# A change to a kernel

A Trainium2 kernel in Tile for eight cores. Each change is traced through the code before it is run; then its result is given, and at the end why.

## The inputs

From the reference program:

~~~python
D_MODEL = 1024
BATCH = 1
SEQ = 2048
DEPTH = 2
HEAD_DIM = 64
ATTN_W = D_MODEL // 2
N_Q_HEADS = ATTN_W // HEAD_DIM
N_KV_HEADS = N_Q_HEADS // 4
GQA_GROUP = N_Q_HEADS // N_KV_HEADS
KV_W = N_KV_HEADS * HEAD_DIM
CONV_W = D_MODEL // 4
CONV_HEADS = CONV_W // HEAD_DIM
CONV_K = 3
FFT_W = D_MODEL // 4
FFT_GROUP_DIM = 64
FFT_GROUPS = FFT_W // FFT_GROUP_DIM
MIX_W = ATTN_W + CONV_W + FFT_W
IN_SIZES = (ATTN_W, KV_W, KV_W, ATTN_W, CONV_W, CONV_W, CONV_W, CONV_W, FFT_W, FFT_W)
IN_W = sum(IN_SIZES)
GRID_W = 64
ROPE_THETA = 10000.0
ROPE_HALF = HEAD_DIM // 2
Q_BLOCK = 128
RMS_EPS = 1e-6
LN_EPS = 1e-5
DEEPNORM_ALPHA = (2 * DEPTH) ** 0.25
DEEPNORM_BETA = (8 * DEPTH) ** -0.25
ADA_SCALE = 0.1
kernel_name = "hybrid_parallel_heads_deepnorm_encoder"
_drawn_inputs = setup_float32
def setup_float32(seed: int = 0) -> dict:
    key = jax.random.key(0)
    ks = jax.random.split(key, 12)
    f32 = jnp.float32
    x = jax.random.normal(ks[0], (BATCH, SEQ, D_MODEL), f32)
    c = jax.random.normal(ks[1], (BATCH, D_MODEL), f32)
    w_ada = jax.random.normal(ks[2], (DEPTH, D_MODEL, 3 * D_MODEL), f32) * (D_MODEL ** -0.5) * ADA_SCALE
    b_ada = jax.random.normal(ks[3], (DEPTH, 3 * D_MODEL), f32) * 0.01
    w_in = jax.random.normal(ks[4], (DEPTH, D_MODEL, IN_W), f32) * (D_MODEL ** -0.5)
    q_gain = 1.0 + 0.05 * jax.random.normal(ks[5], (DEPTH, HEAD_DIM), f32)
    k_gain = 1.0 + 0.05 * jax.random.normal(ks[6], (DEPTH, HEAD_DIM), f32)
    conv_w = jax.random.normal(ks[7], (DEPTH, CONV_K, CONV_W), f32) * (CONV_K ** -0.5)
    f_mix = jax.random.normal(ks[8], (DEPTH, FFT_GROUPS, FFT_GROUP_DIM, FFT_GROUP_DIM), f32) * (FFT_GROUP_DIM ** -0.5)
    w_out = jax.random.normal(ks[9], (DEPTH, MIX_W, D_MODEL), f32) * (MIX_W ** -0.5) * DEEPNORM_BETA
    ln_g = 1.0 + 0.05 * jax.random.normal(ks[10], (DEPTH, D_MODEL), f32)
    ln_b = 0.01 * jax.random.normal(ks[11], (DEPTH, D_MODEL), f32)
    return {"x": x, "c": c, "w_ada": w_ada, "b_ada": b_ada, "w_in": w_in,
            "q_gain": q_gain, "k_gain": k_gain, "conv_w": conv_w, "f_mix": f_mix,
            "w_out": w_out, "ln_g": ln_g, "ln_b": ln_b}
def setup_float32(seed=0):
    import zlib
    import numpy as np
    out = dict(_drawn_inputs(seed))
    spreads = {}
    factors = {'b_ada': 8.0, 'q_gain': 8.0, 'k_gain': 8.0, 'ln_b': 3.952}
    for name, (base, spread) in spreads.items():
        noise = np.random.default_rng([zlib.crc32(name.encode()), seed]).standard_normal(out[name].shape)
        drawn = base * np.exp(spread * noise) if base else spread * noise
        out[name] = __import__('jax').numpy.asarray(drawn.astype(out[name].dtype))
    for name, factor in factors.items():
        out[name] = (out[name] * factor).astype(out[name].dtype)
    return out
def setup_inputs():
    return {k: jnp.asarray(v).astype(jnp.bfloat16) for k, v in setup_float32(0).items()}
~~~

## The kernel

This version passes the check below. Lines that stand in the diff are not repeated here, as marked.

~~~python
import numpy as np
import ml_dtypes
import concourse.bass as bass
from concourse import mybir
BF = mybir.dt.bfloat16
F16 = mybir.dt.float16
F32 = mybir.dt.float32
ALU = mybir.AluOpType
ACTF = mybir.ActivationFunctionType
AX = mybir.AxisListType
G8 = [list(range(8))]
SEQ, D = 2048, 1024
ALPHA = float(4 ** 0.25)
def input_shard_spec():
    eight = ("core_a", "core_b", "hbm")
    return {"x": (None, eight, None), "w_ada": (None, None, eight)}
def _tables():
    inv = 1.0 / (10000.0 ** (np.arange(0, 32, 2, dtype=np.float64) / 32))
    s = np.arange(SEQ)
    ra = (s // 64)[:, None] * inv
    ca = (s % 64)[:, None] * inv
    cos = np.concatenate([np.cos(ra), np.cos(ra), np.cos(ca), np.cos(ca)], 1)
    sin = np.concatenate([-np.sin(ra), np.sin(ra), -np.sin(ca), np.sin(ca)], 1)
    rope = np.stack([cos, sin], 1).reshape(8, 2, 128, 2, 64).transpose(0, 2, 1, 3, 4)
    rope = np.ascontiguousarray(rope.reshape(8, 128, 256)).astype(np.float32)
    n = np.arange(SEQ)
    dft = np.empty((8, 128, 16, 512), np.float32)
    for r in range(8):
        k = np.arange(256) + 256 * r
        ang = 2 * np.pi * ((n[:, None] * k[None, :]) % SEQ) / SEQ
        m = np.concatenate([np.cos(ang), np.sin(ang)], 1) / np.sqrt(SEQ)
        dft[r] = m.reshape(16, 128, 512).transpose(1, 0, 2)
    dft = dft.reshape(8, 128, 16 * 512).astype(ml_dtypes.bfloat16)
    c = np.arange(64)
    ang = 2 * np.pi * ((c[:, None] * c[None, :]) % 64) / 64
    chan = np.zeros((2, 128, 128), np.float32)
    for i in range(2):
        sl = slice(64 * i, 64 * i + 64)
        chan[0, sl, sl] = np.cos(ang) / 8 * 0.5
        chan[1, sl, sl] = -np.sin(ang) / 8 * 0.5
    chan = np.ascontiguousarray(chan.transpose(1, 0, 2)).reshape(128, 256).astype(ml_dtypes.bfloat16)
    mask = np.zeros((8, 128, 2, 8), np.float32)
    for r in range(8):
        if r > 0:
            mask[r, :, 0, r - 1] = 1
        if r < 7:
            mask[r, :, 1, r + 1] = 1
    mask = mask.reshape(8, 128, 16)
    ident = np.eye(128, dtype=np.float32)
    return rope, dft, chan, mask, ident
def kernel(tc, ins, outs):
    nc = tc.nc
    out = outs[0]
    rope_np, dft_np, chan_np, mask_np, ident_np = _tables()
    rope_d = nc.inline_tensor(rope_np, name="c_rope")
    dft_d = nc.inline_tensor(dft_np, name="c_dft")
    chan_d = nc.inline_tensor(chan_np, name="c_chan")
    mask_d = nc.inline_tensor(mask_np, name="c_mask")
    idb_d = nc.inline_tensor(ident_np.astype(ml_dtypes.bfloat16), name="c_idb")
    idh_d = nc.inline_tensor(ident_np.astype(np.float16), name="c_idh")
    pid = nc.sync.partition_id()
# ... lines 62 to 73 stand in the diff
        idb = cst.tile([128, 128], BF, name="idb")
        idh = cst.tile([128, 128], F16, name="idh")
        bc = cst.tile([60, 128], BF, name="bc")
# ... lines 77 to 83 stand in the diff
        chan = cst.tile([128, 2, 128], BF, name="chan")
# ... lines 85 to 149 stand in the diff
            nc.gpsimd.tensor_tensor(out=dst, in0=v[:, 0:n], in1=mhalf[:, 0:n], op=ALU.pow)
        def ln_norm(dst, src):
            st = wk.tile([128, 2, 6], F32, tag="st", name="st", bufs=4)
            mv = wk.tile([128, 2], F32, tag="mv", name="mv", bufs=4)
            rs = wk.tile([128, 1], F32, tag="rs", name="rs", bufs=4)
            for i in range(2):
                nc.vector.bn_stats(out=st[:, i, :], in_=src[:, i * 512:(i + 1) * 512])
            nc.vector.bn_aggr(out=mv[:], in_=st[:])
            rstd_of(rs[:], mv[:, 1:2], 1.0, 1e-5, 1)
            nc.vector.tensor_scalar(out=dst, in0=src, scalar1=mv[:, 0:1], scalar2=rs[:, 0:1], op0=ALU.subtract, op1=ALU.mult)
        for l in range(2):
            def wcols(j, a, b):
# ... lines 162 to 199 stand in the diff
                rs = wk.tile([128, 8], F32, tag="rsq", name="rsq")[:, 0:nh]
                xn_ = wk.tile([128, 8, 64], F16, tag="xnq", name="xnq")[:, 0:nh, :]
                t1 = wk.tile([128, 8, 64], F16, tag="t1", name="t1")[:, 0:nh, :]
                t2 = wk.tile([128, 8, 64], F16, tag="t2", name="t2")[:, 0:nh, :]
                nc.scalar.activation(sq, src, ACTF.Square)
                nc.vector.tensor_reduce(out=ss, in_=sq, axis=AX.X, op=ALU.add)
                rstd_of(rs, ss, 1.0 / 64, 1e-6, nh)
                nc.vector.tensor_tensor(out=xn_, in0=src, in1=rs.unsqueeze(2).to_broadcast([128, nh, 64]), op=ALU.mult)
                ct = tab[:, rt, i, 0, :].unsqueeze(1).to_broadcast([128, nh, 64])
                nc.vector.tensor_tensor(out=t1, in0=xn_, in1=ct, op=ALU.mult)
# ... lines 210 to 221 stand in the diff
            VU = cst.tile([128, 8, 776], BF, name="VU")
            em = cst.tile([128, 2, 2], BF, name="em")
# ... lines 224 to 254 stand in the diff
                i3 = cc.remote_dma_broadcast_einops(EA[:].rearrange("p r a b -> p r (a b)"), em[:].rearrange("p a b -> p (a b)"), remote_sem=cc.sems[2], repeat="R p f -> S p R f")
                cc.wait_inc(cc.sems[0], i1, acquire=[KA[:]])
                cc.wait_inc(cc.sems[1], i2, acquire=[VU[:]])
                cc.wait_inc(cc.sems[2], i3, acquire=[EA[:]])
            VA = VU[:, :, 0:264].rearrange("p r (t g f) -> p r t g f", t=2, g=2)
            UA = VU[:, :, 264:776].rearrange("p r (t f) -> p r t f", t=2)
            KAf = KA[:].rearrange("p r f -> p (r f)")
# ... lines 262 to 423 stand in the diff
                    cc.wait_inc(cc.sems[0], i1, acquire=[ya_[:]])
                nc.sync.dma_start(out=out[0].rearrange("(r t p) f -> t p r f", p=128, t=2)[rt][:, :, n * 512:(n + 1) * 512], in_=ya_[:])
~~~

## The check

Each version is built for the chip and then run in the instruction-level simulator with its race detector on. The run must end, and the outputs must be finite and agree with the reference within bounds. A version can fail by a data race, a semaphore race, a deadlock, NaN or inf, wrong values, a read of memory that it has not written, or a refusal by the build. The simulator fills memory that was never written with NaN and refuses most reads of bytes that still belong to an earlier tile. Tile gives a tile its slot at its first write; tiles of one tag take their slots in the order in which the code first writes them, while other ready work may be reordered; a deadlock over slots is found when the kernel is built.

## Change 1, to the kernel above

~~~diff
--- before.py
+++ after.py
@@ -62,12 +62,15 @@
     with (
         tc.sbuf_pool(name="cst", bufs=1) as cst,
         tc.sbuf_pool(name="wk", bufs=2) as wk,
-        tc.psum_pool(name="pm", bufs=3) as pm_,
+        tc.psum_pool(name="pm", bufs=2) as pm_,
+        tc.psum_pool(name="psm", bufs=1) as sm_,
         tc.psum_pool(name="ps", bufs=2) as ps_,
         tc.psum_pool(name="po", bufs=1) as po_,
     ):
-        def mm(dtype=F32, shape=(128, 512)):
+        def mm(dtype=F32, shape=(128, 2, 512)):
             return pm_.tile(list(shape), dtype, tag="mm", name="mm")
+        def sm(dtype=F32, shape=(128, 512)):
+            return sm_.tile(list(shape), dtype, tag="sm", name="sm")
         xs = [cst.tile([128, D], BF, name=f"x0_{rt}") for rt in range(2)]
         cT = cst.tile([128, 8], BF, name="cT")
         wada = [cst.tile([128, 8, 384], BF, name=f"wada{l}", tag="wada") for l in range(2)]
@@ -77,7 +80,7 @@
         rope = cst.tile([128, 2, 2, 64], F32, name="rope")
         mask = cst.tile([128, 2, 8], F32, name="mask")
         gains = cst.tile([128, 2, 2, 64], BF, name="gains")
-        COLS = [(512, 768), (2304, 2560), (1280, 2048), (0, 512), (768, 1280), (2048, 2304), (2560, 2816)]
+        COLS = [(512, 768), (2304, 2560), (1280, 1536), (1792, 2048), (0, 512), (768, 1280), (2048, 2304), (2560, 2816), (1536, 1792)]
         win = [[cst.tile([128, 8, b - a], BF, name=f"win{l}_{i}", tag=f"win{i}") for i, (a, b) in enumerate(COLS)] for l in range(2)]
         wout = [cst.tile([128, 8, D], BF, name=f"wout{l}", tag="wout") for l in range(2)]
         dft = cst.tile([128, 16, 512], BF, name="dft")
@@ -85,65 +88,79 @@
         fm = cst.tile([128, 2, 2, 128], BF, name="fm")
         lng = [cst.tile([128, D], BF, name=f"lng{l}", tag="lng") for l in range(2)]
         lnb = [cst.tile([128, D], BF, name=f"lnb{l}", tag="lnb") for l in range(2)]
-        ld = nc.sync.dma_start
+        lds = []
+        SYNC = mybir.DependencyInfo(mybir.DependencyClass.Sync, mybir.DependencyReason.DATA)
+        def ld(out, in_, **kw):
+            d = nc.sync.dma_start(out=out, in_=in_, **kw)
+            if len(lds) >= 3:
+                tc.add_manual_dep(d.ins, lds[-3].ins.name, SYNC, reason="keep the DMA queues short")
+            lds.append(d)
+            return d
+        lda = nc.scalar.dma_start
+        lda(out=cT[:], in_=ins["c"].rearrange("o (j p) -> p (o j)", p=128), allow_slow_non_contiguous=True)
+        lda(out=idb[:], in_=idb_d[:, :])
+        lda(out=bc[0:48, :], in_=ins["b_ada"].rearrange("l (t p) -> (l t) p", p=128))
+        lda(out=bc[48:60, :], in_=ins["conv_w"].rearrange("l j (t p) -> (l j t) p", p=128))
+        lda(out=idh[:], in_=idh_d[:, :])
+        ld(out=wada[0][:], in_=ins["w_ada"][0].rearrange("(j p) n -> p j n", p=128))
         for rt in range(2):
             ld(out=xs[rt][:], in_=ins["x"][0, rt * 128:(rt + 1) * 128, :])
-        ld(out=cT[:], in_=ins["c"].rearrange("o (j p) -> p (o j)", p=128), allow_slow_non_contiguous=True)
-        ld(out=wada[0][:], in_=ins["w_ada"][0].rearrange("(j p) n -> p j n", p=128))
-        ld(out=idb[:], in_=idb_d[:, :])
-        ld(out=bc[0:48, :], in_=ins["b_ada"].rearrange("l (t p) -> (l t) p", p=128))
-        ld(out=bc[48:60, :], in_=ins["conv_w"].rearrange("l j (t p) -> (l j t) p", p=128))
         wv = [ins["w_in"][l].rearrange("(j p) n -> p j n", p=128) for l in range(2)]
         def load_w(l, idx):
             for i in idx:
                 a, b = COLS[i]
                 ld(out=win[l][i][:], in_=wv[l][:, :, a:b])
+        ld(out=rope[:].rearrange("p a b c -> p (a b c)"), in_=rope_d[bass.ds(pid, 1), :, :].rearrange("o p f -> p (o f)"))
         load_w(0, [0, 1])
-        ld(out=rope[:].rearrange("p a b c -> p (a b c)"), in_=rope_d[bass.ds(pid, 1), :, :].rearrange("o p f -> p (o f)"))
-        ld(out=idh[:], in_=idh_d[:, :])
         for l in range(2):
             for i, nm in enumerate(("q_gain", "k_gain")):
-                nc.gpsimd.dma_start(out=gains[:, l, i, :], in_=ins[nm][l:l + 1, :].partition_broadcast(128).rearrange("p o f -> p (o f)"))
-        load_w(0, [2, 3])
+                lda(out=gains[:, l, i, :], in_=ins[nm][l:l + 1, :].partition_broadcast(128).rearrange("p o f -> p (o f)"))
+        load_w(0, [2, 3, 4])
         ld(out=mask[:].rearrange("p a b -> p (a b)"), in_=mask_d[bass.ds(pid, 1), :, :].rearrange("o p f -> p (o f)"))
-        load_w(0, [4, 5, 6])
-        ld(out=wada[1][:], in_=ins["w_ada"][1].rearrange("(j p) n -> p j n", p=128))
+        load_w(0, [5, 6, 7, 8])
         ld(out=chan[:].rearrange("p a b -> p (a b)"), in_=chan_d[:, :])
         nc.gpsimd.memset(fm[:], 0.0)
         for l in range(2):
             for g in range(4):
                 po = 64 * (g % 2)
                 ld(out=fm[po:po + 64, l, g // 2, po:po + 64], in_=ins["f_mix"][l, g])
-        ld(out=dft[:].rearrange("p a b -> p (a b)"), in_=dft_d[bass.ds(pid, 1), :, :].rearrange("o p f -> p (o f)"))
-        for l in range(2):
-            ld(out=wout[l][:], in_=ins["w_out"][l].rearrange("(j p) n -> p j n", p=128))
+        dftv = dft_d[bass.ds(pid, 1), :, :].rearrange("o p f -> p (o f)").rearrange("p (a b) -> p a b", b=512)
+        for i in range(4):
+            ld(out=dft[:, 4 * i:4 * i + 4, :], in_=dftv[:, 4 * i:4 * i + 4, :])
+        ld(out=wada[1][:], in_=ins["w_ada"][1].rearrange("(j p) n -> p j n", p=128))
+        def load_out(l):
+            for i in range(2):
+                ld(out=wout[l][:, 4 * i:4 * i + 4, :], in_=ins["w_out"][l, 512 * i:512 * i + 512, :].rearrange("(j p) n -> p j n", p=128))
             ld(out=lng[l][:], in_=ins["ln_g"][l:l + 1, :].partition_broadcast(128).rearrange("p o f -> p (o f)"))
             ld(out=lnb[l][:], in_=ins["ln_b"][l:l + 1, :].partition_broadcast(128).rearrange("p o f -> p (o f)"))
-        load_w(1, range(7))
+        load_out(0)
+        load_w(1, range(9))
+        load_out(1)
         mhalf = cst.tile([128, 16], F32, name="mhalf")
-        nc.gpsimd.memset(mhalf[:], -0.5)
+        nc.vector.memset(mhalf[:], -0.5)
         ones = cst.tile([128, 128], BF, name="ones")
         nc.vector.memset(ones[:], 1.0)
         modm = cst.tile([128, 2, 3], F32, name="modm")
-        moda = cst.tile([128, 8, 2, 3], F32, name="moda")
-        mod = cst.tile([128, 2, 24], F32, name="mod")
+        moda = [cst.tile([128, 8, 3], F32, name=f"moda{l}") for l in range(2)]
+        mod = [cst.tile([128, 24], F32, name=f"mod{l}") for l in range(2)]
         bct = cst.tile([128, 60], F32, name="bct")
-        pbt = mm(BF, (128, 60))
-        nc.tensor.transpose(pbt[:, :], bc[:, :], idb[0:60, 0:60])
-        nc.vector.tensor_copy(bct[:], pbt[:])
-        for l in range(2):
-            pmod = mm(F32, (128, 3))
+        def modulation(l):
+            pmod = sm(F32, (128, 3))
             for t in range(3):
                 for j in range(8):
                     nc.tensor.matmul(pmod[:, t:t + 1], wada[l][:, j, t * 128:(t + 1) * 128], cT[:, j:j + 1],
                                      start=(j == 0), stop=(j == 7))
-            nc.vector.tensor_copy(modm[:, l, :], pmod[:])
-            with tc.collective(replica_groups=G8, shared_outs=[moda[:]], sems=1) as cc:
-                i1 = cc.remote_dma_broadcast_einops(moda[:, :, l, :], modm[:, l, :], remote_sem=cc.sems[0], repeat="R p f -> S p R f")
-                cc.wait_inc(cc.sems[0], i1, acquire=[moda[:]])
-            nc.vector.tensor_tensor(out=mod[:, l, :].rearrange("p (r t) -> p r t", t=3), in0=moda[:, :, l, :],
+            nc.scalar.copy(modm[:, l, :], pmod[:])
+            with tc.collective(replica_groups=G8, shared_outs=[moda[l][:]], sems=1) as cc:
+                i1 = cc.remote_dma_broadcast_einops(moda[l][:], modm[:, l, :], remote_sem=cc.sems[0], repeat="R p f -> S p R f")
+                cc.wait_inc(cc.sems[0], i1, acquire=[moda[l][:]])
+            nc.vector.tensor_tensor(out=mod[l][:].rearrange("p (r t) -> p r t", t=3), in0=moda[l][:],
                                     in1=bct[:, l * 24:(l + 1) * 24].rearrange("p (r t) -> p r t", t=3), op=ALU.add)
-            nc.vector.tensor_scalar(out=mod[:, l, 8:16], in0=mod[:, l, 8:16], scalar1=1.0, scalar2=None, op0=ALU.add)
+            nc.vector.tensor_scalar(out=mod[l][:, 8:16], in0=mod[l][:, 8:16], scalar1=1.0, scalar2=None, op0=ALU.add)
+        pbt = sm(BF, (128, 60))
+        nc.tensor.transpose(pbt[:, :], bc[:, :], idb[0:60, 0:60])
+        nc.scalar.copy(bct[:], pbt[:])
+        modulation(0)
         def rstd_of(dst, src, scale, eps, n):
             v = wk.tile([128, 16], F32, tag="ve", name="ve", bufs=4)
             nc.vector.tensor_scalar(out=v[:, 0:n], in0=src, scalar1=scale, scalar2=eps, op0=ALU.mult, op1=ALU.add)
@@ -162,38 +179,24 @@
                 for i, (c, d) in enumerate(COLS):
                     if c <= a and b <= d:
                         return win[l][i][:, j, a - c:b - c]
-            hT = cst.tile([128, 8, 256], BF, name="hT")
-            for rt in range(2):
-                xn = wk.tile([128, D], BF, tag="xn", name="xn")
-                ln_norm(xn[:], xs[rt][:])
-                pt = mm(BF, (128, 8, 128))
-                for j in range(8):
-                    nc.tensor.transpose(pt[:, j, :], xn[:, j * 128:(j + 1) * 128], idb[:])
-                for j in range(8):
-                    o = hT[:, j, rt * 128:(rt + 1) * 128]
-                    if j % 2 == 0:
-                        nc.scalar.activation(o, pt[:, j, :], ACTF.Identity, bias=mod[:, l, j:j + 1], scale=mod[:, l, 8 + j:9 + j])
-                    else:
-                        nc.vector.tensor_scalar(out=o, in0=pt[:, j, :], scalar1=mod[:, l, 8 + j:9 + j], scalar2=mod[:, l, j:j + 1],
-                                                op0=ALU.mult, op1=ALU.add)
-            def proj_rows(ps, rt, a, b):
-                for j in range(8):
-                    nc.tensor.matmul(ps, hT[:, j, rt * 128:(rt + 1) * 128], wcols(j, a, b), start=(j == 0), stop=(j == 7))
-            def proj_cols(ps, a):
-                for j in range(8):
-                    nc.tensor.matmul(ps, wcols(j, a, a + 128), hT[:, j, :], start=(j == 0), stop=(j == 7))
-            tab = cst.tile([128, 2, 2, 2, 64], F16, name="tab")
+            tab = cst.tile([128, 2, 2, 2, 64], F16, name="tab", tag="tab", bufs=2)
             for rt in range(2):
                 for i in range(2):
                     sc = 0.125 if i == 0 else 1.0
                     nc.vector.scalar_tensor_tensor(out=tab[:, rt, i, 0, :], in0=rope[:, rt, 0, :], scalar=sc, in1=gains[:, l, i, :],
                                                    op0=ALU.mult, op1=ALU.mult)
-                    gsw = gains[:, l, i, :].rearrange("p (h s f) -> p h s f", h=2, s=2)
+                    gsw = gains[:, l, i, :].rearrange("p (h s f) -> p h s f", h=2, s=2)[:, :, ::-1, :]
                     tv = tab[:, rt, i, 1, :].rearrange("p (h s f) -> p h s f", h=2, s=2)
                     rv = rope[:, rt, 1, :].rearrange("p (h s f) -> p h s f", h=2, s=2)
-                    for s in range(2):
-                        nc.vector.scalar_tensor_tensor(out=tv[:, :, s, :], in0=rv[:, :, s, :], scalar=sc, in1=gsw[:, :, 1 - s, :],
-                                                       op0=ALU.mult, op1=ALU.mult)
+                    for h in range(2):
+                        nc.vector.scalar_tensor_tensor(out=tv[:, h], in0=rv[:, h], scalar=sc, in1=gsw[:, h], op0=ALU.mult, op1=ALU.mult)
+            hT = cst.tile([128, 8, 256], F16, name="hT")
+            def proj_rows(ps, rt, a, b):
+                for j in range(8):
+                    nc.tensor.matmul(ps, hT[:, j, rt * 128:(rt + 1) * 128], wcols(j, a, b), start=(j == 0), stop=(j == 7))
+            def proj_cols(ps, a):
+                for j in range(8):
+                    nc.tensor.matmul(ps, wcols(j, a, a + 128), hT[:, j, :], start=(j == 0), stop=(j == 7))
             def norm_rope(dst, src, rt, i, nh):
                 sq = wk.tile([128, 8, 64], F32, tag="sq", name="sq")[:, 0:nh, :]
                 ss = wk.tile([128, 8], F32, tag="ss", name="ss")[:, 0:nh]
@@ -210,12 +213,10 @@
                 xv = xn_.rearrange("p n (h s f) -> p n h s f", h=2, s=2)
                 t2v = t2.rearrange("p n (h s f) -> p n h s f", h=2, s=2)
                 sv = tab[:, rt, i, 1, :].rearrange("p (h s f) -> p h s f", h=2, s=2)
-                for s in range(2):
-                    for h in range(2):
-                        nc.vector.tensor_tensor(out=t2v[:, :, h, s, :], in0=xv[:, :, h, 1 - s, :],
-                                                in1=sv[:, h, s, :].unsqueeze(1).to_broadcast([128, nh, 16]), op=ALU.mult)
+                for h in range(2):
+                    nc.vector.tensor_tensor(out=t2v[:, :, h], in0=xv[:, :, h, ::-1, :],
+                                            in1=sv[:, h].unsqueeze(1).to_broadcast([128, nh, 2, 16]), op=ALU.mult)
                 nc.vector.tensor_tensor(out=dst, in0=t1, in1=t2, op=ALU.add)
-            kr = wk.tile([128, 2, 2, 64], F16, tag="kr", name="kr", bufs=1)
             km = cst.tile([128, 256], F16, name="km")
             KA = cst.tile([128, 8, 256], F16, name="KA")
             vu = cst.tile([128, 776], BF, name="vu")
@@ -224,31 +225,39 @@
             EA = cst.tile([128, 8, 2, 2], BF, name="EA")
             vm = vu[:, 0:264].rearrange("p (t g f) -> p t g f", t=2, g=2)
             um = vu[:, 264:776].rearrange("p (t f) -> p t f", t=2)
-            nc.vector.memset(vm[:, :, :, 64:66], 2.0)
-            pkv = mm(F32, (128, 2, 256))
+            nc.gpsimd.memset(vm[:, :, :, 64:66], 2.0)
             for rt in range(2):
-                proj_rows(pkv[:, rt, :], rt, 512, 768)
-            pk = mm(F16, (128, 256))
-            for rt in range(2):
-                norm_rope(kr[:, rt, :, :], pkv[:, rt, 0:128].rearrange("p (g f) -> p g f", g=2), rt, 1, 2)
-            nc.scalar.copy(vm[:, :, :, 0:64], pkv[:, :, 128:256].rearrange("p t (g f) -> p t g f", g=2))
-            for rt in range(2):
-                nc.tensor.transpose(pk[:, rt * 128:(rt + 1) * 128], kr[:, rt, :, :].rearrange("p g f -> p (g f)"), idh[:])
-            nc.vector.tensor_copy(km[:], pk[:])
-            pu = mm(F32, (128, 2, 256))
-            for rt in range(2):
-                proj_rows(pu[:, rt, :], rt, 2304, 2560)
-            nc.scalar.copy(um, pu[:])
+                xn = wk.tile([128, D], F16, tag="xn", name="xn")
+                ln_norm(xn[:], xs[rt][:])
+                pt = mm(F16, (128, 8, 128))
+                for j in range(8):
+                    nc.tensor.transpose(pt[:, j, :], xn[:, j * 128:(j + 1) * 128], idh[:])
+                for j in range(8):
+                    o = hT[:, j, rt * 128:(rt + 1) * 128]
+                    if j % 2 == 0:
+                        nc.scalar.activation(o, pt[:, j, :], ACTF.Identity, bias=mod[l][:, j:j + 1], scale=mod[l][:, 8 + j:9 + j])
+                    else:
+                        nc.vector.tensor_scalar(out=o, in0=pt[:, j, :], scalar1=mod[l][:, 8 + j:9 + j], scalar2=mod[l][:, j:j + 1],
+                                                op0=ALU.mult, op1=ALU.add)
+                pkv = mm(F32, (128, 512))
+                proj_rows(pkv[:, 0:256], rt, 512, 768)
+                kr = wk.tile([128, 2, 64], F16, tag="kr", name="kr")
+                norm_rope(kr[:], pkv[:, 0:128].rearrange("p (g f) -> p g f", g=2), rt, 1, 2)
+                nc.scalar.copy(vm[:, rt, :, 0:64], pkv[:, 128:256].rearrange("p (g f) -> p g f", g=2))
+                pk = sm(F16, (128, 128))
+                nc.tensor.transpose(pk[:], kr[:].rearrange("p g f -> p (g f)"), idh[:])
+                nc.scalar.copy(km[:, rt * 128:(rt + 1) * 128], pk[:])
+                proj_rows(pkv[:, 256:512], rt, 2304, 2560)
+                nc.scalar.copy(um[:, rt, :], pkv[:, 256:512])
             text = cst.tile([128, 2, 258], F32, name="text")
-            for ct in range(2):
-                pcu = mm(F32, (128, 256))
-                proj_cols(pcu[:], 1280 + ct * 128)
-                cu = wk.tile([128, 256], F32, tag="cu", name="cu")
-                nc.scalar.copy(cu[:], pcu[:])
-                pcc = mm(F32, (128, 256))
-                proj_cols(pcc[:], 1792 + ct * 128)
-                nc.vector.tensor_tensor(out=text[:, ct, 1:257], in0=pcc[:], in1=cu[:], op=ALU.mult)
-                nc.vector.tensor_copy(em[:, ct, :], text[:, ct, 1:257:255])
+            pc = mm(F32, (128, 2, 2, 256))
+            for i, base in enumerate((1280, 1792)):
+                for ct in range(2):
+                    proj_cols(pc[:, i, ct, :], base + ct * 128)
+            cu = wk.tile([128, 2, 256], F32, tag="cu", name="cu", bufs=1)
+            nc.scalar.copy(cu[:], pc[:, 0])
+            nc.vector.tensor_tensor(out=text[:, :, 1:257], in0=pc[:, 1], in1=cu[:], op=ALU.mult)
+            nc.gpsimd.tensor_copy(em[:], text[:, :, 1:257:255])
             with tc.collective(replica_groups=G8, shared_outs=[KA[:], VU[:], EA[:]], sems=3) as cc:
                 i1 = cc.remote_dma_broadcast_einops(KA[:], km[:], remote_sem=cc.sems[0], repeat="R p f -> S p R f")
                 i2 = cc.remote_dma_broadcast_einops(VU[:], vu[:], remote_sem=cc.sems[1], repeat="R p f -> S p R f")
@@ -262,162 +271,181 @@
             KX = [cst.tile([65, 2048], F16, name=f"KX{g}") for g in range(2)]
             for g in range(2):
                 nc.gpsimd.memset(KX[g][64:65, :], 1.0)
-            nc.vector.tensor_copy(KX[0][0:64, :], KAf[0:64, :])
-            ld(out=KX[1][0:64, :], in_=KAf[64:128, :])
-            qr = [cst.tile([128, 8, 66], F16, name=f"qr{rt}") for rt in range(2)]
-            QA = cst.tile([128, 2, 4, 128], F16, name="QA")
-            for rt in range(2):
-                pq = mm()
-                proj_rows(pq[:], rt, 0, 512)
-                norm_rope(qr[rt][:, :, 0:64], pq[:].rearrange("p (n f) -> p n f", n=8), rt, 0, 8)
-                pqa = mm(F16, (128, 4, 128))
-                for p in range(4):
-                    qp = wk.tile([128, 2, 64], F16, tag="qp", name="qp", bufs=4)
-                    nc.gpsimd.tensor_copy(qp[:], qr[rt][:, p:8:4, 0:64])
-                    nc.tensor.transpose(pqa[:, p, :], qp[:].rearrange("p a f -> p (a f)"), idh[:])
-                nc.scalar.copy(QA[:, rt], pqa[:])
             def gate(dst, ps, shape):
                 th = wk.tile([128, 512], BF, tag="th", name="th")[:, 0:shape]
                 nc.scalar.activation(th, ps, ACTF.Tanh, scale=0.5)
                 nc.vector.scalar_tensor_tensor(out=dst, in0=th, scalar=1.0, in1=ps, op0=ALU.add, op1=ALU.mult)
+            qr = [cst.tile([128, 8, 66], F16, name=f"qr{rt}") for rt in range(2)]
+            QA = cst.tile([128, 2, 4, 128], F16, name="QA")
             ga = [cst.tile([128, 512], BF, name=f"ga{rt}") for rt in range(2)]
             for rt in range(2):
-                pg = mm()
-                proj_rows(pg[:], rt, 768, 1280)
-                gate(ga[rt][:], pg[:], 512)
+                pq = mm()
+                proj_rows(pq[:, 0, :], rt, 0, 512)
+                norm_rope(qr[rt][:, :, 0:64], pq[:, 0, :].rearrange("p (n f) -> p n f", n=8), rt, 0, 8)
+                proj_rows(pq[:, 1, :], rt, 768, 1280)
+                gate(ga[rt][:], pq[:, 1, :], 512)
+                pqa = sm(F16, (128, 4, 128))
+                qp = wk.tile([128, 4, 2, 64], F16, tag="qp", name="qp", bufs=2)
+                nc.gpsimd.tensor_copy(qp[:], qr[rt][:, :, 0:64].rearrange("p (g n) f -> p n g f", g=2))
+                for p in range(4):
+                    nc.tensor.transpose(pqa[:, p, :], qp[:, p].rearrange("p a f -> p (a f)"), idh[:])
+                nc.scalar.copy(QA[:, rt], pqa[:])
+            nc.vector.tensor_copy(KX[0][0:64, :], KAf[0:64, :])
+            nc.sync.dma_start(out=KX[1][0:64, :], in_=KAf[64:128, :])
             yT = cst.tile([128, 8, 256], BF, name="yT")
             gf = cst.tile([128, 2, 256], BF, name="gf")
             cbg = cst.tile([128, 2, 256], F32, name="cbg")
-            for ct in range(2):
-                pg = mm(F32, (128, 256))
-                proj_cols(pg[:], 2560 + ct * 128)
-                gate(gf[:, ct, :], pg[:], 256)
-            for ct in range(2):
-                pg = mm(F32, (128, 256))
-                proj_cols(pg[:], 2048 + ct * 128)
-                gc = wk.tile([128, 256], F32, tag="gc", name="gc")
-                gate(gc[:], pg[:], 256)
-                pcb = mm(F32, (128, 256))
-                proj_cols(pcb[:], 1536 + ct * 128)
-                nc.vector.tensor_tensor(out=cbg[:, ct, :], in0=pcb[:], in1=gc[:], op=ALU.mult)
+            def col_gates():
+                pg = mm(F32, (128, 2, 2, 256))
+                for i, base in enumerate((2560, 2048)):
+                    for ct in range(2):
+                        proj_cols(pg[:, i, ct, :], base + ct * 128)
+                gate(gf[:].rearrange("p a b -> p (a b)"), pg[:, 0].rearrange("p a b -> p (a b)"), 512)
+                gc = wk.tile([128, 512], F32, tag="gc", name="gc", bufs=1)
+                gate(gc[:], pg[:, 1].rearrange("p a b -> p (a b)"), 512)
+                pcb = sm(F32, (128, 2, 256))
+                for ct in range(2):
+                    proj_cols(pcb[:, ct, :], 1536 + ct * 128)
+                nc.vector.tensor_tensor(out=cbg[:].rearrange("p a b -> p (a b)"), in0=pcb[:].rearrange("p a b -> p (a b)"), in1=gc[:], op=ALU.mult)
             ya = [cst.tile([128, 8, 64], BF, name=f"ya{rt}") for rt in range(2)]
             def pass1(rt, pp):
-                pmx = wk.tile([128, 4, 4], F32, tag="pmx", name="pmx")
+                pmx = wk.tile([128, 2, 2, 4], F32, tag="pmx", name="pmx")
                 for p in (2 * pp, 2 * pp + 1):
                     for c in range(4):
+                        s1 = mm()
                         for g in range(2):
-                            s1 = mm()
-                            nc.tensor.matmul(s1[:], QA[64 * g:64 * g + 64, rt, p, :], KAf[64 * g:64 * g + 64, c * 512:(c + 1) * 512], start=True, stop=True)
-                            nc.vector.tensor_reduce(out=pmx[:, 2 * g + p % 2, c:c + 1], in_=s1[:], axis=AX.X, op=ALU.max)
+                            nc.tensor.matmul(s1[:, g, :], QA[64 * g:64 * g + 64, rt, p, :], KAf[64 * g:64 * g + 64, c * 512:(c + 1) * 512], start=True, stop=True)
+                        nc.vector.tensor_reduce(out=pmx[:, :, p % 2, c], in_=s1[:], axis=AX.X, op=ALU.max)
+                        yield
                 for g in range(2):
                     h0 = 4 * g + 2 * pp
-                    nc.vector.tensor_reduce(out=qr[rt][:, h0:h0 + 2, 64], in_=pmx[:, 2 * g:2 * g + 2, :], axis=AX.X, op=ALU.max, negate=True)
-            def pass2(rt, pp, g):
-                h0 = 4 * g + 2 * pp
-                pqx = mm(F16, (128, 256))
-                for i in range(2):
-                    nc.tensor.transpose(pqx[0:65, i * 128:(i + 1) * 128], qr[rt][:, h0 + i, 0:65], idh[:])
-                qx = wk.tile([65, 256], F16, tag="qx", name="qx", bufs=4)
-                nc.scalar.copy(qx[:], pqx[0:65, :])
-                po = po_.tile([128, 2, 65], F32, tag="po", name="po")
-                for kg in range(4):
-                    s2 = ps_.tile([128, 4, 256], F32, tag="s2", name="s2")
-                    for i in range(4):
-                        kt = kg * 4 + i
-                        nc.tensor.matmul(s2[:, i, :], KX[g][:, kt * 128:(kt + 1) * 128], qx[:], start=True, stop=True)
-                    pT = wk.tile([128, 4, 256], F16, tag="pT", name="pT", bufs=4)
-                    nc.scalar.activation(pT[:], s2[:], ACTF.Exp)
-                    for i in range(4):
-                        kt = kg * 4 + i
-                        for h in range(2):
-                            nc.tensor.matmul(po[:, h, :], pT[:, i, h * 128:(h + 1) * 128], VA[:, kt // 2, kt % 2, g, 0:65],
-                                             start=(kt == 0 and h == 0), stop=(kt == 15), skip_group_check=True)
-                rl = wk.tile([128, 2], F32, tag="rl", name="rl", bufs=4)
-                nc.vector.reciprocal(rl[:], po[:, :, 64])
-                for i in range(2):
-                    h = h0 + i
-                    nc.vector.scalar_tensor_tensor(out=ya[rt][:, h, :], in0=po[:, i, 0:64], scalar=rl[:, i:i + 1], in1=ga[rt][:, h * 64:(h + 1) * 64],
-                                                   op0=ALU.mult, op1=ALU.mult)
+                    nc.vector.tensor_reduce(out=qr[rt][:, h0:h0 + 2, 64], in_=pmx[:, g], axis=AX.X, op=ALU.max, negate=True)
+            def pass2(rt, pp):
+                for g in range(2):
+                    h0 = 4 * g + 2 * pp
+                    pqx = sm(F16, (128, 256))
+                    for i in range(2):
+                        nc.tensor.transpose(pqx[0:65, i * 128:(i + 1) * 128], qr[rt][:, h0 + i, 0:65], idh[:])
+                    qx = wk.tile([65, 256], F16, tag="qx", name="qx", bufs=4)
+                    nc.scalar.copy(qx[:], pqx[0:65, :])
+                    po = po_.tile([128, 2, 65], F32, tag="po", name="po")
+                    for kg in range(8):
+                        s2 = ps_.tile([128, 2, 256], F32, tag="s2", name="s2")
+                        for i in range(2):
+                            kt = kg * 2 + i
+                            nc.tensor.matmul(s2[:, i, :], KX[g][:, kt * 128:(kt + 1) * 128], qx[:], start=True, stop=True)
+                        pT = wk.tile([128, 2, 256], F16, tag="pT", name="pT", bufs=6)
+                        nc.scalar.activation(pT[:], s2[:], ACTF.Exp)
+                        for i in range(2):
+                            kt = kg * 2 + i
+                            for h in range(2):
+                                nc.tensor.matmul(po[:, h, :], pT[:, i, h * 128:(h + 1) * 128], VA[:, kt // 2, kt % 2, g, 0:65],
+                                                 start=(kt == 0 and h == 0), stop=(kt == 15), skip_group_check=True)
+                        if kg % 2 == 1:
+                            yield
+                    rl = wk.tile([128, 2], F32, tag="rl", name="rl", bufs=4)
+                    nc.vector.reciprocal(rl[:], po[:, :, 64])
+                    for i in range(2):
+                        h = h0 + i
+                        nc.vector.scalar_tensor_tensor(out=ya[rt][:, h, :], in0=po[:, i, 0:64], scalar=rl[:, i:i + 1], in1=ga[rt][:, h * 64:(h + 1) * 64],
+                                                       op0=ALU.mult, op1=ALU.mult)
+            def zipped(a, b):
+                a, b = iter(a), iter(b)
+                live = [a, b]
+                while live:
+                    for it in list(live):
+                        try:
+                            next(it)
+                        except StopIteration:
+                            live.remove(it)
             def fourier():
                 for ct in range(2):
-                    pab = mm()
+                    pab = sm()
                     for kt in range(16):
                         nc.tensor.matmul(pab[:], UA[:, kt // 2, kt % 2, ct * 128:(ct + 1) * 128], dft[:, kt, :], start=(kt == 0), stop=(kt == 15))
                     ab = wk.tile([128, 512], BF, tag="ab", name="ab")
                     nc.scalar.copy(ab[:], pab[:])
-                    pcs = mm(F32, (128, 2, 128))
+                    pf = sm(F32, (128, 256))
                     for i in range(2):
-                        nc.tensor.matmul(pcs[:, i, :], chan[:, i, :], fm[:, l, ct, :], start=True, stop=True)
-                    cs = wk.tile([128, 2, 128], BF, tag="cs", name="cs")
-                    nc.vector.tensor_copy(cs[:], pcs[:])
-                    pf = mm(F32, (128, 256))
-                    for i in range(2):
-                        nc.tensor.matmul(pf[:], cs[:, i, :], ab[:, i * 256:(i + 1) * 256], start=(i == 0), stop=(i == 1))
+                        nc.tensor.matmul(pf[:], cs[:, i, ct, :], ab[:, i * 256:(i + 1) * 256], start=(i == 0), stop=(i == 1))
                     nc.vector.tensor_tensor(out=yT[:, 6 + ct, :], in0=pf[:], in1=gf[:, ct, :], op=ALU.mult)
+            cs = cst.tile([128, 2, 2, 128], BF, name="cs")
+            def chan_mats():
+                pcs = sm(F32, (128, 2, 256))
+                for i in range(2):
+                    nc.tensor.matmul(pcs[:, i, :], chan[:, i, :], fm[:, l].rearrange("p a b -> p (a b)"), start=True, stop=True)
+                nc.scalar.copy(cs[:].rearrange("p i c f -> p i (c f)"), pcs[:])
             def conv():
                 hm = wk.tile([128, 2, 2, 8], F32, tag="hm", name="hm")
                 for sd in range(2):
-                    nc.vector.tensor_tensor(out=hm[:, sd], in0=EA[:, :, :, 1 - sd].rearrange("p r c -> p c r"),
+                    nc.gpsimd.tensor_tensor(out=hm[:, sd], in0=EA[:, :, :, 1 - sd].rearrange("p r c -> p c r"),
                                             in1=mask[:, sd, :].unsqueeze(1).to_broadcast([128, 2, 8]), op=ALU.mult)
                     nc.vector.tensor_reduce(out=text[:, :, 257 * sd], in_=hm[:, sd], axis=AX.X, op=ALU.add)
                 cw = cst.tile([128, 6], F32, name="cw")
-                nc.vector.tensor_scalar(out=cw[:], in0=bct[:, 48 + 6 * l:54 + 6 * l], scalar1=0.5, scalar2=None, op0=ALU.mult)
+                nc.gpsimd.tensor_scalar(out=cw[:], in0=bct[:, 48 + 6 * l:54 + 6 * l], scalar1=0.5, scalar2=0.0, op0=ALU.mult, op1=ALU.add)
                 for ct in range(2):
-                    a = wk.tile([128, 256], F32, tag="cva", name="cva")
-                    nc.vector.tensor_scalar(out=a[:], in0=text[:, ct, 0:256], scalar1=cw[:, ct:ct + 1], scalar2=None, op0=ALU.mult)
-                    for j in (1, 2):
-                        nc.vector.scalar_tensor_tensor(out=a[:], in0=text[:, ct, j:j + 256], scalar=cw[:, 2 * j + ct:2 * j + ct + 1], in1=a[:],
-                                                       op0=ALU.mult, op1=ALU.add)
-                    nc.vector.tensor_tensor(out=yT[:, 4 + ct, :], in0=a[:], in1=cbg[:, ct, :], op=ALU.mult)
-            g1 = cst.tile([128, D], F32, name="g1")
-            def gate_row():
+                    a = [wk.tile([128, 256], F32, tag=f"cva{j}", name="cva", bufs=1) for j in range(3)]
+                    for j in range(3):
+                        nc.gpsimd.tensor_scalar(out=a[j][:], in0=text[:, ct, j:j + 256], scalar1=cw[:, 2 * j + ct:2 * j + ct + 1], scalar2=0.0,
+                                                op0=ALU.mult, op1=ALU.add)
+                    nc.gpsimd.tensor_tensor(out=a[0][:], in0=a[0][:], in1=a[1][:], op=ALU.add)
+                    nc.gpsimd.tensor_tensor(out=a[0][:], in0=a[0][:], in1=a[2][:], op=ALU.add)
+                    nc.gpsimd.tensor_tensor(out=yT[:, 4 + ct, :], in0=a[0][:], in1=cbg[:, ct, :], op=ALU.mult)
+            def gate_out():
+                g1 = cst.tile([128, D], BF, name="g1")
                 for n in range(2):
-                    pg = mm()
+                    pg = sm()
                     for j in range(4):
                         dg = wk.tile([128, 128], BF, tag="dg", name="dg")
                         t = 16 + n * 4 + j
-                        nc.vector.tensor_scalar(out=dg[:], in0=idb[:], scalar1=mod[:, l, t:t + 1], scalar2=None, op0=ALU.mult)
+                        nc.gpsimd.tensor_scalar(out=dg[:], in0=idb[:], scalar1=mod[l][:, t:t + 1], scalar2=0.0, op0=ALU.mult, op1=ALU.add)
                         nc.tensor.matmul(pg[:, j * 128:(j + 1) * 128], ones[:], dg[:], start=True, stop=True)
-                    nc.vector.tensor_scalar(out=g1[:, n * 512:(n + 1) * 512], in0=pg[:], scalar1=1.0, scalar2=None, op0=ALU.add)
-            x1 = [cst.tile([128, D], BF, name=f"x{l + 1}_{rt}", tag=f"x{(l + 1) % 2}_{rt}") for rt in range(2)]
+                    nc.scalar.activation(g1[:, n * 512:(n + 1) * 512], pg[:], ACTF.Copy, bias=1.0)
+                for j in range(8):
+                    nc.gpsimd.tensor_tensor(out=wout[l][:, j, :], in0=wout[l][:, j, :], in1=g1[:], op=ALU.mult)
+            x1 = [cst.tile([128, D], F16, name=f"x{l + 1}_{rt}") for rt in range(2)]
             def finish(rt):
-                pt = mm(BF, (128, 4, 128))
+                pt = sm(BF, (128, 4, 128))
                 yf = ya[rt][:].rearrange("p h f -> p (h f)")
                 for j in range(4):
                     nc.tensor.transpose(pt[:, j, :], yf[:, j * 128:(j + 1) * 128], idb[:])
-                nc.vector.tensor_copy(yT[:, 0:4, rt * 128:(rt + 1) * 128], pt[:])
+                nc.scalar.copy(yT[:, 0:4, rt * 128:(rt + 1) * 128], pt[:])
                 z = wk.tile([128, D], F32, tag="z", name="z")
+                pz = mm()
                 for n in range(2):
                     sl = slice(n * 512, (n + 1) * 512)
-                    pz = mm()
-                    for j in range(8):
-                        nc.tensor.matmul(pz[:], yT[:, j, rt * 128:(rt + 1) * 128], wout[l][:, j, sl], start=(j == 0), stop=(j == 7))
-                    nc.vector.tensor_tensor(out=z[:, sl], in0=pz[:], in1=g1[:, sl], op=ALU.mult)
-                    nc.vector.scalar_tensor_tensor(out=z[:, sl], in0=xs[rt][:, sl], scalar=ALPHA, in1=z[:, sl], op0=ALU.mult, op1=ALU.add)
-                zn = wk.tile([128, D], BF, tag="zn", name="zn")
+                    for j in (4, 5, 6, 7, 0, 1, 2, 3):
+                        nc.tensor.matmul(pz[:, n, :], yT[:, j, rt * 128:(rt + 1) * 128], wout[l][:, j, sl], start=(j == 4), stop=(j == 3))
+                    nc.vector.scalar_tensor_tensor(out=z[:, sl], in0=xs[rt][:, sl], scalar=ALPHA, in1=pz[:, n, :], op0=ALU.mult, op1=ALU.add)
+                zn = wk.tile([128, D], F16, tag="zn", name="zn")
                 ln_norm(zn[:], z[:])
                 nc.vector.tensor_tensor(out=zn[:], in0=zn[:], in1=lng[l][:], op=ALU.mult)
-                nc.vector.tensor_tensor(out=x1[rt][:], in0=zn[:], in1=lnb[l][:], op=ALU.add)
-            pass1(0, 0)
-            pass1(0, 1)
-            pass2(0, 0, 0)
-            pass2(0, 0, 1)
+                if l == 0:
+                    nc.vector.tensor_tensor(out=x1[rt][:], in0=zn[:], in1=lnb[l][:], op=ALU.add)
+                else:
+                    xb = cst.tile([128, D], BF, name=f"xo{rt}", tag=f"x0_{rt}")
+                    nc.vector.tensor_tensor(out=xb[:], in0=zn[:], in1=lnb[l][:], op=ALU.add)
+                    x1[rt] = xb
+            for _ in pass1(0, 0):
+                pass
+            chan_mats()
+            col_gates()
+            zipped(pass2(0, 0), pass1(0, 1))
             fourier()
             conv()
-            gate_row()
-            pass1(1, 0)
-            pass2(0, 1, 0)
-            pass2(0, 1, 1)
+            gate_out()
+            zipped(pass2(0, 1), pass1(1, 0))
             finish(0)
-            pass1(1, 1)
-            for pp in range(2):
-                for g in range(2):
-                    pass2(1, pp, g)
+            zipped(pass2(1, 0), pass1(1, 1))
+            if l == 0:
+                modulation(1)
+            for _ in pass2(1, 1):
+                pass
             finish(1)
             xs = x1
         for rt in range(2):
             for n in range(2):
-                tag = ("win3", "win4", "dft", "wout")[2 * rt + n]
+                tag = ("win4", "win5", "dft", "wout")[2 * rt + n]
                 ya_ = cst.tile([128, 8, 512], BF, name=f"yall{rt}{n}", tag=tag)
                 with tc.collective(replica_groups=G8, shared_outs=[ya_[:]], sems=1) as cc:
                     i1 = cc.remote_dma_broadcast_einops(ya_[:], xs[rt][:, n * 512:(n + 1) * 512], remote_sem=cc.sems[0], repeat="R p f -> S p R f")
~~~

### Trace

1. The hunks in order.
 - Pools and helpers: `pm` goes to 2 slots of (128, 2, 512); the new pool `psm` has one slot, tag `sm`.
 - `COLS`: nine column ranges.
 - Loads: `ld` is wrapped with a dependency on `lds[-3]`; `lda` issues from the scalar queue; dft and wout are split; wada[1] moves later.
 - `moda` and `mod` become one tile per layer; `modulation(1)` moves inside layer 0.
 - `hT`, `xn` and `pt` become F16; `tab` gets 2 slots; reversed slices `::-1` appear.
 - K, V and u projections merge into a per-row-tile loop; `pc`, `pq` and `pg` each hold two banks.
 - pass1 and pass2 become generators joined by `zipped`; `s2` shrinks to one bank.
 - `chan_mats` is new, conv moves to gpsimd, and `gate_out` scales `wout` in place.
 - `x1` becomes F16, `xb` takes tag `x0_{rt}`, and the output tags are renumbered.

2. PSUM. `mm` has 2 slots x 4096 B = 4 banks. `sm` has 1. `s2` is 2*256*4 = 2048 B, so 2 slots give 2 banks. `po` takes 1. The total is exactly 8.
 Matmul outputs: `pc[:, i, ct, :]` is 1024 B at offset 2048*i + 1024*ct, inside one bank. `s1[:, g, :]`, `pq[:, n, :]` and `pz[:, n, :]` are one bank each. No output straddles a bank.

3. Does a shared bank lose a sum? In `pkv`, `proj_rows(pkv[:, 0:256]...)` ends with stop at j=7 before columns 256:512 begin with start. That start clears bits for the bank and keeps data, as the Trainium skill states in its PSUM page. ACT and DVE readers of 0:256 share the bank with the second group; Tile orders same-bank accesses of two engines.
 `po` still starts only at kt=0, h=0; h=1 finds clear bits and overwrites. With kt = kg*2+i, kg=7 reaches kt=15 and the stop. In pass1 the two row tiles (partitions 0 and 64) write g=0 and g=1, which are different banks. `pz` runs j = 4,5,6,7,0,1,2,3 with start at 4 and stop at 3. All sums hold.

4. SBUF space, in bytes per partition, rounded to 32.
 cst, first part: x0 4096, cT 32, wada 6144, identities 512, bc 256, rope/mask/gains 1600, win 2816*16 = 45056, wout 16384, dft 16384, chan/fm 1536, lng/lnb 4096, small tiles 992; running total 97088.
 cst, second part: tab 2048, hT 4096, km/KA/vu/VU/em/EA 18688, text 2080, KX 8192, qr/QA/ga 6208, yT/gf/cbg/ya 9216, cs 1024, cw 32, g1 2048, x1 and x2 8192. cst reaches 158912.
 wk: statistics 768, xn 4096, sq 4096, ss/rsq 128, xnq/t1/t2 6144, kr 512, cu 2048, th 2048, qp 2048, gc 2048, pmx 128, qx 2048, pT 6144, rl 128, ab 2048, hm 256, cva 3072, dg 512, z 8192, zn 4096; together 50560.
 The sum is 209472. The SBUF page gives about 208 KiB usable, so about 3,400 B remain even with the never-written `x2` tiles counted. It fits, narrowly.

5. Can the chained loads close a cycle? Each `ld` from the fourth on waits for the one three back. Order: wada0, x, rope, win0 0..8 with mask between, chan, eight fm loads, four dft, wada1, wout0, lng0, lnb0, then win1 0..8, wout1, lng1, lnb1.
 wada1 needs the wada slot, freed by `modulation(0)`, whose inputs are wada0 and cT (scalar queue). win1 index 8 needs `col_gates` of layer 0, whose inputs all lie earlier. wout1 needs layer 0's `finish`, whose wout0 is earlier.
 The KX[1] copy is also a sync DMA that layer 0 needs, and it is written after the wout1 load. It uses plain `nc.sync.dma_start`, so it carries no edge to a blocked load; the scheduler may place it while slot-blocked loads wait. The former code also put a wout[1] load ahead of that copy. No cycle.
 The argument order (new instruction, then name of the earlier one) is taken as "the first depends on the named one"; the opposite reading would make `x` wait on later loads. A name as recorded dependency fits the first reading, though the printed lines do not settle it.

6. `sm` has one slot: does any tile need a later one to be released? pbt is copied, then pmod is copied. pk, pqa, pqx, pcs, pcb, pf and finish's `pt` each have one reader, which names no later `sm` tile. pab goes to `ab` before `pf` is written. gate_out's `pg` is read by the activation before the next. During `zipped`, pass1 takes only `mm`, pass2 only `sm`, `s2` and `po`. Closed.

7. Generators. pass1 yields 2*4 = 8 times, pass2 2*4 = 8 times. First trip: pass2(0,0) reads `qr[0]` heads 0,1, whose column 64 was written by the drained pass1(0,0). Middle: g=1 reads heads 4,5. Meanwhile pass1(0,1) writes column 64 of heads 2,3,6,7. Last: the ninth `next` runs both tails, so pass2(0,1) finds its maxima; the same holds for pass1(1,0) and (1,1). `pmx[:, :, p % 2, c]` takes the two maxima over g, and `pmx[:, g]` reduces to heads 4g+2pp and the next. The qp map, head = 4g+n, matches the old `p:8:4`.

8. Reversed slices. `xv[:, :, h, ::-1, :]` pairs output s with input 1-s, as the removed loops did; `gsw` does the same. Shapes are [128, nh, 2, 16] on all three operands: three free dims, matching the "three 3-D patterns" of tensor_tensor if the partition dim is separate. Whether the slicer accepts a negative step stays a builder risk.

9. Engine legality. gpsimd touches text, cw, cbg, EA, mask, idb, mod, g1, wout, qr and other tiles of `cst` and `wk`: all SBUF. DVE ops with PSUM have one PSUM input each (`pc[:, 1]` with cu, `pz` with xs, `pcb` with gc). Transposes keep F16 with idh, BF with idb. F16 hT against BF win mixes two 2-byte floats, as pT with VA did. `pid` is used only on sync loads.

10. Values. `wout *= 1 + gate` by column equals scaling pz by g1; `gate_out()` precedes `finish(0)`. `cs[:, i, ct, :]` equals the old per-ct product. text columns 0 and 257 are written by `conv` before its taps. Every projected range lies inside one COLS entry, 1536 in index 8 included. Factors 0.5 and 2.0 are unchanged.

11. Late collective and output. `modulation(1)` writes its own `moda[1]` and reads wada1, loaded by then; every core runs the same order. mod[1] is written before layer 1 reads it. Layer 1's xb is BF in the slot of x0, last read in layer 0's `finish`; yall tiles are 8192 B, matching win4 and win5.

12. Weighing. No certain fault was met. The riskiest access is the slot-blocked load chain beside the KX[1] copy, closed by `nc.sync.dma_start(out=KX[1][0:64, :]` being outside the chain. Remaining doubts are the narrow SBUF margin and builder acceptance of `::-1`. The forecast is a pass.

Verdict before the run: it passes the check (chance of passing: 77 in 100).

### Result

The version passed the check.

## Why change 1 passed

A near version read memory that it had not written, or went out of bounds:

~~~text
concourse.bass_interp.WorkerFailure: Worker process crashed during simulation: 2 (exit code 1), 3 (exit code 1), 5 (exit code 1), 6 (exit code 1), 7 (exit code 1)
Worker 2 raised RuntimeError: Attempt to read data for sbuf tensor bct_216 (id: 51) accessed memory that's uninitialized
(The other workers' errors are in this exception's `raised`, and on stderr.)
~~~

From that version to this one:

~~~diff
--- before.py
+++ after.py
@@ -158,8 +158,8 @@
                                     in1=bct[:, l * 24:(l + 1) * 24].rearrange("p (r t) -> p r t", t=3), op=ALU.add)
             nc.vector.tensor_scalar(out=mod[l][:, 8:16], in0=mod[l][:, 8:16], scalar1=1.0, scalar2=None, op0=ALU.add)
-        modulation(0)
         pbt = sm(BF, (128, 60))
         nc.tensor.transpose(pbt[:, :], bc[:, :], idb[0:60, 0:60])
         nc.scalar.copy(bct[:], pbt[:])
+        modulation(0)
         def rstd_of(dst, src, scale, eps, n):
             v = wk.tile([128, 16], F32, tag="ve", name="ve", bufs=4)
~~~

The change puts the body of the old modulation loop into `def modulation(l)`, so `modulation(0)` becomes a call whose place decides the order of reads and writes. Inside it, `in1=bct[:, l * 24:(l + 1) * 24]` reads `bct`, for l = 0 its columns 0 to 23. The only printed writer of that tile is `nc.scalar.copy(bct[:], pbt[:])`. In this version `pbt`, the transpose and that copy all stand before the call, so the add's read follows a write that Tile has already recorded and waits for it. The kernel before the change was protected alike: its transpose and copy preceded its loop.

The near version differs only in calling `modulation(0)` ahead of `pbt`. Its message names `bct_216` as uninitialized. It does not print the reading instruction, but the add is the only read of `bct` that the near version writes ahead of the copy: the other reads, in `modulation(1)` and `conv`, come later in layer 0 or after. The rule, from the code and the message: dependencies follow the order in which the code writes accesses, so a read written before its only write has nothing to wait for. Defining the function early is harmless; calling it early is not.

`modulation(1)` comes much later, in layer 0, and reads columns 24 to 47 of the tile already written.

On a chip. No chip run of this version is shown, and a pass in the simulator leaves that open.

The trace in hindsight. The forecast was right. No step tested the place the near version breaks: step 6 says only "pbt is copied, then pmod is copied", about slots, and no step asks who writes `bct` before `modulation(0)` reads it. Step 5 even gives `modulation(0)` only wada0 and cT as inputs, which leaves out `bct` and so `bc` and `idb`; both of these load through `lda`, outside the chain, so its finding of no cycle survives. Step 7 is false in "Meanwhile pass1(0,1) writes column 64": those two reductions stand after its eight yields and are written at the ninth `next`, whereas the transposes for g=1 come at the fifth `next` of `pass2`. Its finding survives. The slot and SBUF sums recount, at 209472 bytes in all. The pass settles for this build the `::-1` slices, the space margin and the load chain, whose edge direction in step 5 was a guess. Step 4 rests partly on the usable size given by the SBUF page.

To carry over. When straight-line code becomes a function called from a new place, list every tile its body reads and check that each one's writer stands before the first call, not merely before or after the definition.
